# Tensor-engine order in the expert loop: next block's transposes split around the first down-projection group, and the PSUM preparation before the loop

A Trainium2 kernel in raw Bass, reviewed for correctness before it was run.

## The reference

~~~python
import jax, jax.numpy as jnp
from jax import lax
import numpy as np
D_MODEL = 1024
BATCH = 1
SEQ = 1024
DEPTH = 1
N_META = 16
BLOCK = 128
WINDOW = 128
NORM_EPS = 1e-6
SWA_HEADS = 8
SWA_KV_HEADS = 2
SWA_HEAD_DIM = 64
SWA_GROUP = SWA_HEADS // SWA_KV_HEADS
SWA_WIDTH = SWA_HEADS * SWA_HEAD_DIM
SWA_KV_WIDTH = SWA_KV_HEADS * SWA_HEAD_DIM
MLA_HEADS = 8
MLA_Q_LORA = 256
MLA_KV_LORA = 128
MLA_NOPE_DIM = 64
MLA_ROPE_DIM = 32
MLA_V_DIM = 64
MLA_QK_DIM = MLA_NOPE_DIM + MLA_ROPE_DIM
MLA_WIDTH = MLA_HEADS * MLA_V_DIM
ROPE_THETA = 10000.0
MIX_WIDTH = SWA_WIDTH + MLA_WIDTH
IN_SIZES = (SWA_WIDTH, SWA_KV_WIDTH, SWA_KV_WIDTH, MLA_Q_LORA, MLA_KV_LORA, MLA_ROPE_DIM)
IN_WIDTH = SWA_WIDTH + 2 * SWA_KV_WIDTH + MLA_Q_LORA + MLA_KV_LORA + MLA_ROPE_DIM
N_EXPERTS = 32
TOP_K = 4
D_FF = 1024
SWIGLU_LIMIT = 7.0
SWIGLU_ALPHA = 1.702
MOE_BLOCK = 128
kernel_name = "hymba_swa_mla_moe_encoder_block"
def rms_norm(x, g):
    xf = x.astype(jnp.float32)
    y = xf * lax.rsqrt(jnp.mean(xf * xf, axis=-1, keepdims=True) + NORM_EPS)
    return (y * g.astype(jnp.float32)).astype(x.dtype)
def alibi_slopes(n):
    return jnp.asarray(2.0 ** (-8.0 * np.arange(1, n + 1) / n), dtype=jnp.float32)
def apply_rope(x, pos):
    half = x.shape[-1] // 2
    inv = 1.0 / (ROPE_THETA ** (jnp.arange(half, dtype=jnp.float32) / half))
    ang = pos.astype(jnp.float32)[:, None] * inv[None, :]
    cos = jnp.cos(ang)[None, :, None, :]
    sin = jnp.sin(ang)[None, :, None, :]
    xf = x.astype(jnp.float32)
    x1, x2 = xf[..., :half], xf[..., half:]
    return jnp.concatenate([x1 * cos - x2 * sin, x1 * sin + x2 * cos], axis=-1).astype(x.dtype)
def sink_softmax(s, sink):
    m = jnp.maximum(jnp.max(s, axis=-1, keepdims=True), sink)
    p = jnp.exp(s - m)
    return p / (jnp.sum(p, axis=-1, keepdims=True) + jnp.exp(sink - m))
def _band_attend(q, k, v, dist, valid, slopes, sink):
    scale = SWA_HEAD_DIM ** -0.5
    s = jnp.einsum('bnqkgd,bnskd->bnkgqs', q, k, preferred_element_type=jnp.float32) * scale
    bias = -slopes.reshape(SWA_KV_HEADS, SWA_GROUP)[None, :, :, None, None] * dist[:, None, None].astype(jnp.float32)
    s = jnp.where(valid[:, None, None], s + bias, -jnp.inf)
    p = sink_softmax(s, sink.astype(jnp.float32).reshape(SWA_KV_HEADS, SWA_GROUP)[:, :, None, None])
    return jnp.einsum('bnkgqs,bnskd->bnqkgd', p.astype(v.dtype), v)
def windowed_gqa(q, k, v, sink):
    b, L = q.shape[0], q.shape[1]
    S = L - N_META
    nb = S // BLOCK
    slopes = alibi_slopes(SWA_HEADS)
    km, kr = k[:, :N_META], k[:, N_META:]
    vm, vr = v[:, :N_META], v[:, N_META:]
    qm = q[:, :N_META].reshape(b, 1, N_META, SWA_KV_HEADS, SWA_GROUP, SWA_HEAD_DIM)
    k_mb = jnp.concatenate([km, kr[:, :BLOCK]], axis=1)[:, None]
    v_mb = jnp.concatenate([vm, vr[:, :BLOCK]], axis=1)[:, None]
    d_r = N_META + jnp.arange(BLOCK)[None, :] - jnp.arange(N_META)[:, None]
    dist_m = jnp.concatenate([jnp.zeros((N_META, N_META), jnp.int32), d_r], axis=1)[None]
    valid_m = jnp.concatenate([jnp.ones((N_META, N_META), bool), d_r <= WINDOW], axis=1)[None]
    out_m = _band_attend(qm, k_mb, v_mb, dist_m, valid_m, slopes, sink)
    qr = q[:, N_META:].reshape(b, nb, BLOCK, SWA_KV_HEADS, SWA_GROUP, SWA_HEAD_DIM)
    def band(t_real, t_meta):
        tp = jnp.pad(t_real, ((0, 0), (BLOCK, BLOCK), (0, 0), (0, 0)))
        tp = tp.reshape(b, nb + 2, BLOCK, SWA_KV_HEADS, SWA_HEAD_DIM)
        win = jnp.concatenate([tp[:, :-2], tp[:, 1:-1], tp[:, 2:]], axis=2)
        meta = jnp.broadcast_to(t_meta[:, None], (b, nb, N_META, SWA_KV_HEADS, SWA_HEAD_DIM))
        return jnp.concatenate([meta, win], axis=2)
    qpos = jnp.arange(nb)[:, None] * BLOCK + jnp.arange(BLOCK)[None, :]
    kpos = (jnp.arange(nb)[:, None] - 1) * BLOCK + jnp.arange(3 * BLOCK)[None, :]
    d = jnp.abs(qpos[:, :, None] - kpos[:, None, :])
    in_range = (kpos >= 0) & (kpos < S)
    valid_w = (d <= WINDOW) & in_range[:, None, :]
    dist_r = jnp.concatenate([jnp.zeros((nb, BLOCK, N_META), d.dtype), d], axis=-1)
    valid_r = jnp.concatenate([jnp.ones((nb, BLOCK, N_META), bool), valid_w], axis=-1)
    out_r = _band_attend(qr, band(kr, km), band(vr, vm), dist_r, valid_r, slopes, sink)
    return jnp.concatenate([out_m.reshape(b, N_META, SWA_WIDTH), out_r.reshape(b, S, SWA_WIDTH)], axis=1)
def latent_attention(q_lat, kv_lat, k_rope, q_lat_g, w_q_up, kv_lat_g, w_kv_up, q_g, k_g):
    b, L = q_lat.shape[0], q_lat.shape[1]
    S = L - N_META
    nb = S // BLOCK
    pos = jnp.arange(L)
    q = (rms_norm(q_lat, q_lat_g) @ w_q_up).reshape(b, L, MLA_HEADS, MLA_QK_DIM)
    kv = (rms_norm(kv_lat, kv_lat_g) @ w_kv_up).reshape(b, L, MLA_HEADS, MLA_NOPE_DIM + MLA_V_DIM)
    k_nope, v = kv[..., :MLA_NOPE_DIM], kv[..., MLA_NOPE_DIM:]
    k = jnp.concatenate([k_nope, jnp.broadcast_to(k_rope[:, :, None, :], (b, L, MLA_HEADS, MLA_ROPE_DIM))], axis=-1)
    q = rms_norm(q, q_g)
    k = rms_norm(k, k_g)
    q = jnp.concatenate([q[..., :MLA_NOPE_DIM], apply_rope(q[..., MLA_NOPE_DIM:], pos)], axis=-1)
    k = jnp.concatenate([k[..., :MLA_NOPE_DIM], apply_rope(k[..., MLA_NOPE_DIM:], pos)], axis=-1)
    scale = MLA_QK_DIM ** -0.5
    def attend(qb):
        s = jnp.einsum('bqhd,bshd->bhqs', qb, k, preferred_element_type=jnp.float32) * scale
        p = jax.nn.softmax(s, axis=-1)
        return jnp.einsum('bhqs,bshd->bqhd', p.astype(v.dtype), v)
    out_m = attend(q[:, :N_META]).reshape(b, N_META, MLA_WIDTH)
    qr = q[:, N_META:].reshape(b, nb, BLOCK, MLA_HEADS, MLA_QK_DIM).transpose(1, 0, 2, 3, 4)
    out_r = lax.map(attend, qr)
    out_r = out_r.transpose(1, 0, 2, 3, 4).reshape(b, S, MLA_WIDTH)
    return jnp.concatenate([out_m, out_r], axis=1)
def clamped_swiglu(g, u):
    g = jnp.minimum(g, SWIGLU_LIMIT)
    u = jnp.clip(u, -SWIGLU_LIMIT, SWIGLU_LIMIT)
    return (u + 1.0) * (g * jax.nn.sigmoid(SWIGLU_ALPHA * g))
def moe_ffn(h, router_w, router_b, w_gate, b_gate, w_up, b_up, w_down, b_down):
    T, D = h.shape
    logits = jnp.dot(h, router_w, preferred_element_type=jnp.float32) + router_b.astype(jnp.float32)
    top_logit, top_idx = lax.top_k(logits, TOP_K)
    gate = jax.nn.softmax(top_logit, axis=-1)
    TK = T * TOP_K
    flat_e = top_idx.reshape(TK)
    flat_tok = jnp.repeat(jnp.arange(T, dtype=jnp.int32), TOP_K)
    flat_g = gate.reshape(TK)
    order = jnp.argsort(flat_e)
    se, stok, sg = flat_e[order], flat_tok[order], flat_g[order]
    counts = jnp.bincount(flat_e, length=N_EXPERTS)
    padded = (counts + MOE_BLOCK - 1) // MOE_BLOCK * MOE_BLOCK
    pad_end = jnp.cumsum(padded)
    pad_start = pad_end - padded
    start = jnp.cumsum(counts) - counts
    dest = pad_start[se] + jnp.arange(TK, dtype=jnp.int32) - start[se]
    n_blocks = (TK + N_EXPERTS * (MOE_BLOCK - 1)) // MOE_BLOCK
    P = n_blocks * MOE_BLOCK
    slot_tok = jnp.zeros((P,), jnp.int32).at[dest].set(stok)
    slot_gate = jnp.zeros((P,), jnp.float32).at[dest].set(sg)
    block_e = jnp.minimum(jnp.searchsorted(pad_end, jnp.arange(n_blocks) * MOE_BLOCK, side='right'), N_EXPERTS - 1)
    xs = h[slot_tok].reshape(n_blocks, MOE_BLOCK, D)
    def expert_block(args):
        xb, e = args
        g = xb @ w_gate[e] + b_gate[e]
        u = xb @ w_up[e] + b_up[e]
        return clamped_swiglu(g, u) @ w_down[e] + b_down[e]
    ys = lax.map(expert_block, (xs, block_e)).reshape(P, D)
    ys = (ys.astype(jnp.float32) * slot_gate[:, None]).astype(h.dtype)
    return jnp.zeros_like(h).at[slot_tok].add(ys)
def setup_inputs(seed: int = 0) -> dict:
    key = jax.random.key(seed)
    ks = jax.random.split(key, 24)
    f32 = jnp.float32
    def nrm(k, shape, scale):
        return jax.random.normal(k, shape, f32) * scale
    def gain(k, shape):
        return 1.0 + 0.05 * jax.random.normal(k, shape, f32)
    L = DEPTH
    return {
        "x": nrm(ks[0], (BATCH, SEQ, D_MODEL), 1.0),
        "meta_tokens": nrm(ks[1], (N_META, D_MODEL), 1.0),
        "attn_norm_g": gain(ks[2], (L, D_MODEL)),
        "w_in": nrm(ks[3], (L, D_MODEL, IN_WIDTH), D_MODEL ** -0.5),
        "swa_q_norm_g": gain(ks[4], (L, SWA_HEAD_DIM)),
        "swa_k_norm_g": gain(ks[5], (L, SWA_HEAD_DIM)),
        "swa_sink": nrm(ks[6], (L, SWA_HEADS), 0.5),
        "mla_q_lat_norm_g": gain(ks[7], (L, MLA_Q_LORA)),
        "w_mla_q_up": nrm(ks[8], (L, MLA_Q_LORA, MLA_HEADS * MLA_QK_DIM), MLA_Q_LORA ** -0.5),
        "mla_kv_lat_norm_g": gain(ks[9], (L, MLA_KV_LORA)),
        "w_mla_kv_up": nrm(ks[10], (L, MLA_KV_LORA, MLA_HEADS * (MLA_NOPE_DIM + MLA_V_DIM)), MLA_KV_LORA ** -0.5),
        "mla_q_norm_g": gain(ks[11], (L, MLA_QK_DIM)),
        "mla_k_norm_g": gain(ks[12], (L, MLA_QK_DIM)),
        "w_out": nrm(ks[13], (L, MIX_WIDTH, D_MODEL), MIX_WIDTH ** -0.5),
        "ffn_norm_g": gain(ks[14], (L, D_MODEL)),
        "router_w": nrm(ks[15], (L, D_MODEL, N_EXPERTS), D_MODEL ** -0.5),
        "router_b": nrm(ks[16], (L, N_EXPERTS), 0.01),
        "w_gate": nrm(ks[17], (L, N_EXPERTS, D_MODEL, D_FF), D_MODEL ** -0.5),
        "b_gate": nrm(ks[18], (L, N_EXPERTS, D_FF), 0.01),
        "w_up": nrm(ks[19], (L, N_EXPERTS, D_MODEL, D_FF), D_MODEL ** -0.5),
        "b_up": nrm(ks[20], (L, N_EXPERTS, D_FF), 0.01),
        "w_down": nrm(ks[21], (L, N_EXPERTS, D_FF, D_MODEL), D_FF ** -0.5),
        "b_down": nrm(ks[22], (L, N_EXPERTS, D_MODEL), 0.01),
    }
def reference(x, meta_tokens, attn_norm_g, w_in, swa_q_norm_g, swa_k_norm_g, swa_sink,
              mla_q_lat_norm_g, w_mla_q_up, mla_kv_lat_norm_g, w_mla_kv_up, mla_q_norm_g,
              mla_k_norm_g, w_out, ffn_norm_g, router_w, router_b, w_gate, b_gate, w_up, b_up,
              w_down, b_down):
    b, S, D = x.shape
    meta = jnp.broadcast_to(meta_tokens.astype(x.dtype)[None], (b, N_META, D))
    h = jnp.concatenate([meta, x], axis=1)
    L = h.shape[1]
    split_at = [int(i) for i in np.cumsum(IN_SIZES)[:-1]]
    for l in range(DEPTH):
        a = rms_norm(h, attn_norm_g[l])
        proj = a @ w_in[l]
        q_s, k_s, v_s, q_lat, kv_lat, k_rope = jnp.split(proj, split_at, axis=-1)
        q_s = rms_norm(q_s.reshape(b, L, SWA_HEADS, SWA_HEAD_DIM), swa_q_norm_g[l])
        k_s = rms_norm(k_s.reshape(b, L, SWA_KV_HEADS, SWA_HEAD_DIM), swa_k_norm_g[l])
        v_s = v_s.reshape(b, L, SWA_KV_HEADS, SWA_HEAD_DIM)
        y_a = windowed_gqa(q_s, k_s, v_s, swa_sink[l])
        y_b = latent_attention(q_lat, kv_lat, k_rope, mla_q_lat_norm_g[l], w_mla_q_up[l],
                               mla_kv_lat_norm_g[l], w_mla_kv_up[l], mla_q_norm_g[l], mla_k_norm_g[l])
        h = h + jnp.concatenate([y_a, y_b], axis=-1) @ w_out[l]
        m = rms_norm(h, ffn_norm_g[l]).reshape(b * L, D)
        h = h + moe_ffn(m, router_w[l], router_b[l], w_gate[l], b_gate[l], w_up[l], b_up[l],
                        w_down[l], b_down[l]).reshape(b, L, D)
    return h[:, N_META:]
_drawn_inputs = setup_inputs
def setup_inputs(seed=0):
    import zlib
    import numpy as np
    out = dict(_drawn_inputs(seed))
    spreads = {}
    factors = {'swa_sink': 3.428,
     'mla_q_lat_norm_g': 3.522,
     'mla_q_norm_g': 3.163,
     'mla_k_norm_g': 3.238,
     'b_gate': 8.0,
     'b_up': 8.0,
     'b_down': 8.0,
     'swa_k_norm_g': 2.69}
    for name, (base, spread) in spreads.items():
        noise = np.random.default_rng([zlib.crc32(name.encode()), seed]).standard_normal(out[name].shape)
        drawn = base * np.exp(spread * noise) if base else spread * noise
        out[name] = __import__('jax').numpy.asarray(drawn.astype(out[name].dtype))
    for name, factor in factors.items():
        out[name] = (out[name] * factor).astype(out[name].dtype)
    return out
~~~

## The kernel before

This version passed the check below.

Parts that the change does not touch are left out, as marked.

~~~python
from contextlib import ExitStack
import concourse.bass as bass
from concourse import mybir
F32 = mybir.dt.float32
I32 = mybir.dt.int32
U32 = mybir.dt.uint32
ALU = mybir.AluOpType
ACT = mybir.ActivationFunctionType
AX = mybir.AxisListType
P = 128
D = 1024
SEQ = 1024
META = 16
KEYS = SEQ + META
TILES = SEQ // P
MT = TILES
DC = D // P
EPS = 1e-6
SWA_HEADS, SWA_KV, HD = 8, 2, 64
PAIRS = SWA_HEADS // SWA_KV
BAND = 3 * P + META
MLA_HEADS, NOPE, ROPE, VD = 8, 64, 32, 64
QK = NOPE + ROPE
Q_LORA, KV_LORA = 256, 128
C_K, C_V, C_QL = 512, 640, 768
C_KVL, C_KR, C_END = 1024, 1152, 1184
PROJ = [(0, 512), (1024, C_END), (512, 1024)]
E, TOPK, FF = 32, 4, 1024
FC = FF // P
SLOTS = 176
WIDTHS = (124, 128, 132, 136, 144, 152, 160, SLOTS)
HALF = SLOTS // 2
GROUP = 8
ROUNDS = -(-SEQ // SLOTS)
MOST = (SEQ * TOPK - E) // SLOTS + E
BLOCKS = -(-MOST // GROUP) * GROUP
LEAST = -(-SEQ * TOPK // SLOTS)
LIMIT, ALPHA = 7.0, 1.702
# ... lines 39 to 46 left out
class Mem:
    def __init__(self, nc, ctx):
        self.nc, self.ctx = nc, ctx
    def sb(self, name, shape, dt=F32):
        return self.ctx.enter_context(self.nc.sbuf_tensor(name, shape, dt))
    def ps(self, name, shape):
        return self.ctx.enter_context(self.nc.psum_tensor(name, shape, F32))
    def sem(self, name):
        return self.ctx.enter_context(self.nc.semaphore(name))
# ... lines 56 to 62 left out
def project(nc, io, keep):
    with ExitStack() as ctx:
# ... lines 65 to 161 left out
        CONSTS = 16 * (len(consts) + len(gain_cols))
        with nc.Block() as block:
            @block.sync
            def _(sp):
                def load_x(t):
                    if t >= 3:
                        sp.wait_ge(xT_done, 2 * (t - 2))
                    src = io["meta_tokens"] if t == MT else io["x"][0, t * P:(t + 1) * P, :]
                    sp.dma_start(xt[0:rows(t), t % 3, :], src).then_inc(x_in[t % 3], 16)
                load_x(0)
                for k in range(DC):
# ... lines 173 to 183 left out
            def _(act):
                link = chain(act, act_own)
                with nc.allow_non_contiguous_dma(reason="gains to one per partition, a few KiB in all"):
                    act.dma_start(ident[:], io["ident"]).then_inc(ident_in, 16)
                    act.dma_start(g_attn[:], io["attn_norm_g"][0].rearrange("(k p) -> p k", p=P))\
                        .then_inc(g_attn_in, 16)
                def x_stats(t):
                    n = rows(t)
                    act.wait_ge(x_in[t % 3], 16 * (t // 3 + 1))
                    link(nc.scalar.activation(square[0:n, :], xt[0:n, t % 3, :], ACT.Square,
                                              accum_out=x_stat[0:n, t, 0:1]))
# ... lines 195 to 281 left out
            def _(dve):
# ... lines 283 to 329 left out
                for s in range(MT + 1):
# ... lines 331 to 360 left out
                    H = MLA_HEADS
# ... lines 362 to 389 left out
            def _(pe):
# ... lines 391 to 411 left out
                def transpose_x(t):
                    n = rows(t)
                    pe.wait_ge(x_normed, t + 1)
                    for b, freed in ((0, normT_lo), (1, normT_hi)):
                        if t >= 1:
                            pe.wait_ge(freed, t)
                        for k in range(4):
                            c = (4 * b + k) * P
                            last = nc.tensor.transpose(xT_bank[:, b, k * P:k * P + n],
                                                       xt[0:n, t % 3, c:c + P], ident[0:n, 0:n])
                        last.then_inc(xT_done, 1)
                pe.wait_ge(ident_in, 16)
                transpose_x(0)
                for s in range(-1, MT + 1):
# ... lines 426 to 440 left out
                    if s >= 0:
# ... lines 442 to 444 left out
                        for hf in range(2):
                            bank = start_job(s, f"kv{hf}")
                            nc.tensor.matmul(bank[0:n, :], latT[:, 2, 0:n], w_kvup[:, hf * 512:(hf + 1) * 512],
                                             start=True, stop=True).then_inc(job_done, 1)
                        for hf in range(2) if s < MT else ():
                            bank = start_job(s, f"q{hf}")
                            for k in range(2):
                                last = nc.tensor.matmul(bank[:, 0:4 * QK], latT[:, k, :],
                                                        w_qup[:, k, hf * 4 * QK:(hf + 1) * 4 * QK],
                                                        start=(k == 0), stop=(k == 1))
# ... lines 455 to 469 left out
def attend(nc, io, keep):
    UNITS = MLA_HEADS + SWA_HEADS
    with ExitStack() as ctx:
# ... lines 473 to 504 left out
        mla_qT, mla_kT, mla_v = keep["mla_qT"], keep["mla_kT"], keep["mla_v"]
        ident = keep["ident"]
        const_in = m.sem("const_in_a")
        w_out_in = m.sem("w_out_in")
# ... lines 509 to 533 left out
        for n in range(TILES * UNITS + 8):
# ... lines 535 to 537 left out
            if 0 < n <= TILES * UNITS:
# ... lines 539 to 541 left out
                dve_T.append(("unit", n - 1))
            if i == 9 and t < TILES:
                act_T.append(("meta", t))
            if i == 3 and t >= 1:
                act_T.append(("mixed", t - 1))
                dve_T.append(("mixed", t - 1))
            if i == 5 and t >= 1:
                fills.append(("out", t - 1))
        at_fill = {x: j for j, x in enumerate(fills)}
# ... lines 551 to 576 left out
        with nc.Block() as block:
# ... lines 578 to 607 left out
            def _(act):
# ... lines 609 to 611 left out
                for n in range(TILES * UNITS + 8):
                    t, i = divmod(n, UNITS)
                    u = n - 1
                    if 0 <= u < TILES * UNITS and u % UNITS < MLA_HEADS:
                        if u >= 2:
                            act.wait_ge(values_done, u - 1)
                        copy_T(("unit", u), probsT[:, u % 2, 0:4, :].rearrange("p k q -> p (k q)"), act_bank[:])
                    if i == 10 and t < TILES:
                        if t >= 1:
                            act.wait_ge(mla_done, t)
                        copy_T(("meta", t), meta_pT[:], act_bank[:, 0:P])
                    if i == 3 and t >= 1:
                        if t >= 2:
                            act.wait_ge(scores_done, at_fill["out", t - 2] + 1)
                        copy_T(("mixed", t - 1), mixedT[:, 0:4, :].rearrange("p k q -> p (k q)"), act_bank[:])
                    if i == 2 and t >= 1:
                        act.wait_ge(sink_diff, t)
                        nc.scalar.activation(sink_exp[:], sink_exp[:], ACT.Exp).then_inc(sink_done, 1)
# ... lines 630 to 634 left out
                    if i < MLA_HEADS:
                        act.wait_ge(max_ready, t * MLA_HEADS + i + 1)
                        if i == 0 and t >= 1:
                            act.wait_ge(mla_mixed, t)
                        nc.scalar.activation(meta_p[:, i * META:(i + 1) * META], meta_s[:, t % 2, i, :], ACT.Exp,
# ... lines 640 to 643 left out
                    else:
                        h = i - MLA_HEADS
                        w0, w1 = window(t)
                        act.wait_ge(band_ready, band_units(n))
                        if h == 0 and t >= 1:
                            act.wait_ge(swa_mixed, t)
                        nc.scalar.activation(probs[:, n % 2, 0:w1 - w0], biased[:, n % 2, 0:w1 - w0], ACT.Exp,
# ... lines 651 to 653 left out
            def _(dve):
# ... lines 655 to 666 left out
                for n in range(TILES * UNITS + 8):
                    t, i = divmod(n, UNITS)
                    if i == 6 and t >= 1:
                        j = at_fill["out", t - 1]
                        dve.wait_ge(resid_in[(t - 1) % 2], 16 * ((t - 1) // 2 + 1))
# ... lines 672 to 697 left out
                    if 0 <= u < TILES * UNITS:
# ... lines 699 to 707 left out
                        last.then_inc(dve_T_out, 1)
                    if i == 6 and t + 1 < TILES:
                        take_meta(t + 1)
                    if i == 11 and t < TILES:
                        dve.wait_ge(mla_done, t + 1)
                        dve.wait_ge(exp_done, t * UNITS + MLA_HEADS)
                        link(v.tensor_tensor(mla_inv[:], real_sum[:], meta_sum[:], ALU.add))
                        link(v.reciprocal(mla_inv[:], mla_inv[:]))
                        v.tensor_tensor(mixed[:, 512:1024].rearrange("p (h c) -> p h c", c=VD),
                                        mla_bank[:].rearrange("p (h c) -> p h c", c=VD),
                                        spread(mla_inv[:], VD), ALU.mult).then_inc(mla_mixed, 1)
                    if i == 1 and t >= 1:
                        dve.wait_ge(exp_done, t * UNITS)
                        v.tensor_tensor(sink_exp[:], sink[:], neg_band[:], ALU.add).then_inc(sink_diff, 1)
                    if i == 2 and t >= 1:
                        dve.wait_ge(sink_done, t)
                        dve.wait_ge(values_done, t * UNITS)
                        link(v.tensor_tensor(swa_inv[:], band_sum[:], sink_exp[:], ALU.add))
                        link(v.reciprocal(swa_inv[:], swa_inv[:]))
                        v.tensor_tensor(mixed[:, 0:512].rearrange("p (h c) -> p h c", c=HD),
                                        swa_bank[:].rearrange("p (h c) -> p h c", c=HD),
                                        spread(swa_inv[:], HD), ALU.mult).then_inc(swa_mixed, 1)
                    if i == 3 and t >= 1:
                        dve.wait_ge(dve_T_done, at_dve["mixed", t - 1] + 1)
                        if t >= 2:
# ... lines 733 to 735 left out
            def _(pe):
                def meta_scores(t):
                    if t >= 2:
                        pe.wait_ge(swa_mixed, t - 1)
                    for h in range(MLA_HEADS):
                        last = nc.tensor.matmul(swa_bank[:, h * META:(h + 1) * META], mla_qT[:, h, cols(t)],
                                                mla_kT[:, h, cols(MT)], start=True, stop=True)
                    last.then_inc(meta_done, 1)
                def scores(n):
                    t, i = divmod(n, UNITS)
                    j = at_fill["unit", n]
                    bank = score_bank[:, j % 2, :]
                    wait_fill_free(pe, j)
                    if i < MLA_HEADS:
                        for half in range(2):
                            last = nc.tensor.matmul(bank[:, half * 512:(half + 1) * 512], mla_qT[:, i, cols(t)],
                                                    mla_kT[:, i, half * 512:(half + 1) * 512], start=True, stop=True)
                    else:
                        g, pair = divmod(i - MLA_HEADS, PAIRS)
                        r = slice(g * HD, (g + 1) * HD)
                        for at, key, keys, _, _ in band_parts(t):
                            last = nc.tensor.matmul(bank[:, at:at + keys], swa_qT[r, pair, cols(t)],
                                                    swa_kT[r, key:key + keys], start=True, stop=True)
                    last.then_inc(scores_done, 1)
                def transpose_probs(n):
                    t, i = divmod(n, UNITS)
                    pe.wait_ge(exp_done, n + 1)
                    if i < MLA_HEADS:
                        if at_act["unit", n]:
                            pe.wait_ge(act_T_out, at_act["unit", n])
                        for k in range(4):
                            last = nc.tensor.transpose(act_bank[:, k * P:(k + 1) * P],
                                                       probs[:, n % 2, k * P:(k + 1) * P], ident[:])
                        last.then_inc(act_T_done, 1)
                    if at_dve["unit", n]:
                        pe.wait_ge(dve_T_out, at_dve["unit", n])
                    if i < MLA_HEADS:
                        for k in range(4):
                            last = nc.tensor.transpose(dve_bank[:, k * P:(k + 1) * P],
                                                       probs[:, n % 2, (4 + k) * P:(5 + k) * P], ident[:])
                    else:
                        for at, _, keys, _, slot in band_parts(t):
                            last = nc.tensor.transpose(dve_bank[0:keys, slot * P:(slot + 1) * P],
                                                       probs[:, n % 2, at:at + keys], ident[:])
                    last.then_inc(dve_T_done, 1)
                def values(n):
                    t, i = divmod(n, UNITS)
                    pe.wait_ge(dve_T_out, at_dve["unit", n] + 1)
                    if i < MLA_HEADS:
                        pe.wait_ge(act_T_out, at_act["unit", n] + 1)
                        if i == 0 and t >= 1:
                            pe.wait_ge(mla_mixed, t)
                        for k in range(DC):
                            last = nc.tensor.matmul(mla_bank[:, i * VD:(i + 1) * VD], probsT[:, n % 2, k, :],
                                                    mla_v[:, k, i, :], start=(i == 0 and k == 0), stop=False,
                                                    skip_group_check=True)
                    else:
                        h = i - MLA_HEADS
# ... lines 794 to 803 left out
                for n in range(TILES * UNITS + 8):
                    t, i = divmod(n, UNITS)
                    if i == 5 and t + 1 < TILES:
                        meta_scores(t + 1)
                    if t < TILES:
                        scores(n)
                    if 0 < n <= TILES * UNITS:
                        transpose_probs(n - 1)
                    if i == 9 and t < TILES:
                        pe.wait_ge(act_T_out, at_act["meta", t])
                        nc.tensor.transpose(act_bank[:, 0:P], meta_p[:], ident[:]).then_inc(act_T_done, 1)
                    if 1 < n <= TILES * UNITS + 1:
                        values(n - 2)
                    if i == 10 and t < TILES:
                        pe.wait_ge(act_T_out, at_act["meta", t] + 1)
                        if t == 0:
                            pe.wait_ge(v_meta_in, 16 * MLA_HEADS)
                        nc.tensor.matmul(mla_bank[:], meta_pT[:], v_meta[:].rearrange("p h c -> p (h c)"),
                                         start=False, stop=True, skip_group_check=True).then_inc(mla_done, 1)
                    if i == 3 and t >= 1:
                        pe.wait_ge(swa_mixed, t)
                        pe.wait_ge(mla_mixed, t)
                        for bank, out, done, key, c0 in ((act_bank, act_T_out, act_T_done, at_act["mixed", t - 1], 0),
                                                         (dve_bank, dve_T_out, dve_T_done, at_dve["mixed", t - 1], 4)):
                            pe.wait_ge(out, key)
                            for k in range(4):
                                c = (c0 + k) * P
                                last = nc.tensor.transpose(bank[:, k * P:(k + 1) * P], mixed[:, c:c + P], ident[:])
                            last.then_inc(done, 1)
                    if i == 5 and t >= 1:
                        j = at_fill["out", t - 1]
                        wait_fill_free(pe, j)
# ... lines 836 to 845 left out
def route(nc, io, keep):
    with ExitStack() as ctx:
# ... lines 848 to 884 left out
        count_bank = m.ps("count_bank", [P, 512])
        ident, gates, slot_i = keep["ident"], keep["gates"], keep["slot_i"]
        g_ffn_in = m.sem("g_ffn_in")
        const_in = m.sem("const_in_r")
# ... lines 889 to 912 left out
        with nc.Block() as block:
# ... lines 914 to 965 left out
            def _(dve):
# ... lines 967 to 1044 left out
                link(v.tensor_scalar(filled[:], filled[:], -float(SLOTS), None, ALU.add))
                link(v.tensor_scalar(width_no[:], filled[:], float(WIDTHS[0]), None, ALU.is_gt))
                for width in WIDTHS[1:-1]:
                    link(v.scalar_tensor_tensor(width_no[:], filled[:], float(width), width_no[:],
                                                ALU.is_gt, ALU.add))
                link(v.tensor_scalar(owner[:], owner[:], float(E), float(len(WIDTHS)), ALU.is_ge, ALU.mult))
                v.tensor_tensor(keep["width_i"][:], width_no[:], owner[:], ALU.add)
                link(v.tensor_copy(keep["blocks_i"][:], block_end[:, E - 1:E]))
            @block.tensor
            def _(pe):
                for t in range(TILES + 1):
                    if t < TILES:
                        pe.wait_ge(h_normed, t + 1)
                        for b, freed in ((0, normT_lo), (1, normT_hi)):
                            if t >= 1:
                                pe.wait_ge(freed, t)
                            for k in range(4):
                                c = (4 * b + k) * P
                                last = nc.tensor.transpose(xT_bank[:, b, k * P:(k + 1) * P],
                                                           normed[:, t % 2, c:c + P], ident[:])
                            last.then_inc(xT_done, 1)
                    if t >= 1:
# ... lines 1067 to 1077 left out
                nc.tensor.matmul(rank_bank[:, 0:TILES * E], tri[:], sel[:].rearrange("p t e -> p (t e)"),
                                 start=True, stop=False)
                nc.tensor.matmul(rank_bank[:, 0:TILES * E], ones[:], before[:, 0:TILES, :].rearrange("p t e -> p (t e)"),
                                 start=False, stop=True)
                nc.tensor.matmul(count_bank[:, 0:E], ones[:], before[:, TILES, :], start=True, stop=True)\
                    .then_inc(ranked, 1)
def experts(nc, io, keep):
    with ExitStack() as ctx:
        m = Mem(nc, ctx)
        HF = FF // 2
# ... lines 1088 to 1104 left out
        spare = m.sb("spare", [P, 8])
        g_bank = m.ps("g_bank", [P, 2, 512])
        u_bank = m.ps("u_bank", [P, 2, 512])
        act_bank = m.ps("act_bank_e", [P, 512])
        dve_bank = m.ps("dve_bank_e", [P, 512])
        down_bank = m.ps("down_bank", [P, 2, 512])
        ident = keep["ident"]
        gate_in = [m.sem(f"gate_in{i}") for i in range(2)]
        up_in = [m.sem(f"up_in{i}") for i in range(2)]
        down_in = [m.sem(f"down_in{i}") for i in range(2)]
        bias_in = m.sem("bias_in")
        slots_in = m.sem("slots_in")
        slots_seen = m.sem("slots_seen")
        spare_set = m.sem("spare_set")
        x_in = m.sem("x_in_e")
        x_done = [m.sem(f"x_done{i}") for i in range(2)]
        x_out = [m.sem(f"x_out{i}") for i in range(2)]
# ... lines 1122 to 1127 left out
        g_sig_ready = m.sem("g_sig_ready")
        hidden_ready = m.sem("hidden_ready")
        down_done = m.sem("down_done")
        down_read = m.sem("down_read")
        bias_set = m.sem("bias_set")
        y_stored = m.sem("y_stored")
        y_zero = m.sem("y_zero")
        with nc.Block() as block:
            @block.sync
            def _(sp):
                def expert_of(b):
                    return sp.value_load(keep["owner_i"][0:1, bass.ds(b, 1)], min_val=0, max_val=E - 1)
                def load_biases(e):
                    for i, name in enumerate(("b_gate", "b_up", "b_down")):
                        sp.dma_start(bias_rows[i * FC:(i + 1) * FC, :],
                                     io[name][bass.ds(e, 1), :].rearrange("one (f p) -> (one f) p", p=P))\
                            .then_inc(bias_in, 16)
                def load(e, b=None):
                    for half in range(2):
# ... lines 1147 to 1152 left out
                    for half in range(2):
                        c = slice(half * HF, (half + 1) * HF)
                        if b is not None:
                            sp.wait_ge(down_done, b * DC + 4 * (half + 1))
                        sp.dma_start(w_down[:, half], io["w_down"][bass.ds(e, 1), :, c]
                                     .rearrange("one (k p) n -> p (one k) n", p=P)).then_inc(down_in[half], 16)
                count = sp.value_load(keep["blocks_i"][0:1, 0:1], min_val=1, max_val=BLOCKS)
                first = expert_of(0)
# ... lines 1161 to 1174 left out
            def _(pool):
                def gather(b):
# ... lines 1177 to 1181 left out
                    for j in range(2):
                        pool.indirect_dma_start(
                            out=x_rows[:, j, :], out_offset=None, in_=io["rows"],
                            in_offset=bass.IndirectOffsetOnAxis(ap=slot_rows[:, j:j + 1], axis=0),
                            bounds_check=last_token, oob_is_err=False).then_inc(x_in, 16)
                count = pool.value_load(keep["blocks_i"][0:1, 0:1], min_val=1, max_val=BLOCKS)
                last_token = pool.to_reg(SEQ - 1)
# ... lines 1189 to 1209 left out
            def _(act):
                count = act.value_load(keep["blocks_i"][0:1, 0:1], min_val=1, max_val=BLOCKS)
                def x_copies(b):
                    for i in range(2):
                        act.wait_ge(x_done[0], b * 2 + (i + 1))
                        nc.scalar.copy(xT[:, 4 * i:4 * i + 2, :].rearrange("p k q -> p (k q)"),
                                       g_bank[:, i, 0:2 * SLOTS]).then_inc(x_out[0], 1)
                nc.scalar.copy(spare[:, 1:2], ident[:, 0:1]).then_inc(down_read, 2)
                nc.scalar.copy(spare[:, 0:1], ident[:, 0:1]).then_inc(y_out[0], 1)
                x_copies(0)
                def y_copy(turn, half):
# ... lines 1221 to 1223 left out
                with act.Fori(0, BLOCKS // GROUP) as group:
                    with act.If(group * GROUP < count):
                        with act.Fori(0, GROUP) as turn:
                            b = act.snap(group * GROUP + turn)
                            with act.If(b < count):
# ... lines 1229 to 1236 left out
                                for c in range(DC):
                                    act.wait_ge(down_done, b * DC + (c + 1))
                                    nc.scalar.activation(yT[:, c, :], down_bank[:, c % 2, 0:SLOTS], ACT.Identity,
                                                         bias=bias_down[:, c:c + 1]).then_inc(down_read, 1)
                                    if c == 5:
                                        act.wait_ge(y_stored, b * 16 + 16)
# ... lines 1243 to 1246 left out
            def _(dve):
                v = nc.vector
                count = dve.value_load(keep["blocks_i"][0:1, 0:1], min_val=1, max_val=BLOCKS)
                def x_copies(b):
                    for i in range(2):
                        dve.wait_ge(x_done[1], b * 2 + (i + 1))
                        if i == 0:
                            at = 2 * SLOTS
                            v.tensor_copy(bias_gu[:, 0:FC], u_bank[:, i, at:at + FC])
                            v.tensor_scalar(bias_gu[:, FC:2 * FC], u_bank[:, i, at + FC:at + 2 * FC], 1.0, None, ALU.add)
                            v.tensor_copy(bias_next[:], u_bank[:, i, at + 2 * FC:at + 3 * FC])
                        v.tensor_copy(xT[:, 4 * i + 2:4 * i + 4, :].rearrange("p k q -> p (k q)"),
                                      u_bank[:, i, 0:2 * SLOTS]).then_inc(x_out[1], 1)
                v.memset(spare[:, 2:3], 0.0).then_inc(gu_read, 2)
                v.memset(spare[:, 5:6], 0.0).then_inc(y_out[1], 1)
                v.memset(y_rows[:], 0.0)
                v.memset(yT[:], 0.0).then_inc(y_zero, 1)
                x_copies(0)
                def y_copy(turn, half):
                    dve.wait_ge(y_done[1], turn * 2 + (2 - half))
                    v.tensor_copy(y_rows[:, 1, half * 512:(half + 1) * 512], dve_bank[0:HALF, :])\
                        .then_inc(y_out[1], 1)
                with dve.Fori(0, BLOCKS // GROUP) as group:
                    with dve.If(group * GROUP < count):
                        with dve.Fori(0, GROUP) as turn:
                            b = dve.snap(group * GROUP + turn)
                            with dve.If(b < count):
                                dve.wait_ge(x_out[1], b * 2 + 2)
                                dve.wait_ge(down_read, b * DC + 2)
                                v.tensor_copy(bias_down[:], bias_next[:]).then_inc(bias_set, 1)
                                for f in range(FC + 1):
                                    if f < FC:
                                        dve.wait_ge(gu_done, b * FC + (f + 1))
                                        if f >= 2:
                                            dve.wait_ge(hidden_ready, b * FC + (f - 1))
                                        v.tensor_scalar(g_in[:, f % 2, :], g_bank[:, f % 2, 0:SLOTS], bias_gu[:, f:f + 1],
                                                        LIMIT, ALU.add, ALU.min).then_inc(g_ready, 1)
                                        v.tensor_scalar(u_in[:, f % 2, :], u_bank[:, f % 2, 0:SLOTS],
                                                        bias_gu[:, FC + f:FC + f + 1], 1.0 + LIMIT, ALU.add, ALU.min)\
                                            .then_inc(gu_read, 1)
                                    if f >= 1:
                                        s = f - 1
                                        dve.wait_ge(sig_ready, b * FC + f)
                                        v.tensor_tensor(g_sig[:, s % 2, :], g_in[:, s % 2, :], sig[:, s % 2, :], ALU.mult)\
                                            .then_inc(g_sig_ready, 1)
                                        dve.wait_ge(g_sig_ready, b * FC + f)
                                        v.scalar_tensor_tensor(hidden[:, s, :], u_in[:, s % 2, :], 1.0 - LIMIT, g_sig[:, s % 2, :],
                                                               ALU.max, ALU.mult).then_inc(hidden_ready, 1)
                                    if f == 2:
                                        y_copy(b, 1)
                                x_copies(b + 1)
                                dve.wait_ge(y_stored, b * 16 + 16)
                                y_copy(b, 0)
                        dve.nop()
                y_copy(count, 1)
            @block.tensor
            def _(pe):
                def transpose_x(b, last_b):
                    pe.wait_ge(x_in, b * 32 + 32)
                    pe.wait_ge(bias_in, b * 48 + 48)
                    for x in range(4):
                        i, reader = divmod(x, 2)
                        bank = (g_bank, u_bank)[reader]
                        if reader == 0 and last_b is not None:
                            pe.wait_ge(gu_read, last_b * FC + (FC + 1 + i))
                        for c in range(2):
                            for j in range(2):
                                at, k = (2 * c + j) * HALF, 2 * x + c
                                last = nc.tensor.transpose(bank[:, i, at:at + HALF], x_rows[:, j, k * P:(k + 1) * P],
                                                           ident[0:HALF, 0:HALF])
                        if x == 1:
                            at = 2 * SLOTS
                            last = nc.tensor.transpose(bank[:, i, at:at + 3 * FC], bias_rows[:],
                                                       ident[0:3 * FC, 0:3 * FC])
                        last.then_inc(x_done[reader], 1)
                def transpose_y(turn, half):
                    banks = (act_bank, dve_bank)
                    read = turn * DC + (1 if half else 5)
                    pe.wait_ge(down_read, read)
                    for j in range(2):
                        pe.wait_ge(y_out[j], turn * 2 + (2 - half))
                    for k in range(4):
                        if k == 3:
                            pe.wait_ge(down_read, read + 1)
                        for j, bank in enumerate(banks):
                            last = nc.tensor.transpose(bank[0:HALF, k * P:(k + 1) * P],
                                                       yT[:, 4 * half + k, j * HALF:(j + 1) * HALF], ident[:])
                            if k == 3:
                                last.then_inc(y_done[j], 1)
                def products(b, width):
                    n = width // 2
                    def taken(ap):
                        return ap.rearrange("p (j s) -> p j s", j=2)[:, :, 0:n]
                    for out in x_out:
                        pe.wait_ge(out, b * 2 + 2)
                    for f in range(FC):
                        half, c = divmod(f, FC // 2)
                        if c == 0:
                            pe.wait_ge(gate_in[half], b * 16 + 16)
                            pe.wait_ge(up_in[half], b * 16 + 16)
                        pe.wait_ge(gu_read, b * FC + (f + 1))
                        for w, bank in ((w_gate, g_bank), (w_up, u_bank)):
                            for k in range(DC):
                                last = nc.tensor.matmul(taken(bank[:, f % 2, 0:SLOTS]),
                                                        w[:, half, k, c * P:(c + 1) * P], taken(xT[:, k, :]),
                                                        start=(k == 0), stop=(k == DC - 1))
                        last.then_inc(gu_done, 1)
                        if f == 0:
                            transpose_y(b, 1)
                            pe.load(next_no, keep["width_i"][0:1, bass.ds(b + 1, 1)])
                    transpose_x(b + 1, b)
                    pe.wait_ge(hidden_ready, b * FC + (FC - 1))
                    for c in range(DC):
                        half, c4 = divmod(c, DC // 2)
                        if c4 == 0:
                            pe.wait_ge(down_in[half], b * 16 + 16)
                        pe.wait_ge(down_read, b * DC + (c + 1))
                        for k in range(FC):
                            if c == 0 and k == FC - 1:
                                pe.wait_ge(hidden_ready, b * FC + FC)
                            last = nc.tensor.matmul(taken(down_bank[:, c % 2, 0:SLOTS]),
                                                    w_down[:, half, k, c4 * P:(c4 + 1) * P], taken(hidden[:, k, :]),
                                                    start=(k == 0), stop=(k == FC - 1))
                        last.then_inc(down_done, 1)
                        if c == 4:
                            transpose_y(b, 0)
                for bank in (g_bank, u_bank, down_bank):
                    for i in range(2):
                        nc.tensor.matmul(bank[:, i, WIDTHS[0] // 2:SLOTS], ident[:], ident[:, 0:SLOTS - WIDTHS[0] // 2],
                                         start=True, stop=True)
                def choose(b, width_no, lo, hi):
                    if hi - lo == 1:
                        products(b, WIDTHS[lo])
                        return
                    mid = (lo + hi) // 2
                    with pe.If_lt(width_no, mid):
                        choose(b, width_no, lo, mid)
                    with pe.Else():
                        choose(b, width_no, mid, hi)
                    pe.nop()
                transpose_x(0, None)
                pe.wait_ge(y_zero, 1)
                count = pe.value_load(keep["blocks_i"][0:1, 0:1], min_val=1, max_val=BLOCKS)
                this_no, next_no = pe.alloc_register("this_no"), pe.alloc_register("next_no")
                pe.load(next_no, keep["width_i"][0:1, 0:1])
                with pe.Fori(0, BLOCKS // GROUP) as group:
                    with pe.If(group * GROUP < count):
                        with pe.Fori(0, GROUP) as turn:
                            b = pe.snap(group * GROUP + turn)
                            with pe.If(b < count):
                                pe.reg_mov(this_no, next_no)
                                choose(b, this_no, 0, len(WIDTHS))
                        pe.nop()
                transpose_y(count, 1)
def combine(nc, io, keep):
    with ExitStack() as ctx:
        m = Mem(nc, ctx)
        picked = m.sb("picked_c", [P, TILES, TOPK, D])
        acc = keep["h"]
        rows_in = [m.sem(f"rows_in{t}") for t in range(TILES)]
        added = m.sem("added")
        summed = m.sem("summed")
        out_stored = m.sem("out_stored")
        with nc.Block() as block:
            @block.sync
            def _(sp):
                for t in range(TILES):
                    sp.wait_ge(summed, t + 1)
                    sp.dma_start(io["out"][0, t * P:(t + 1) * P, :], acc[:, t, :]).then_inc(out_stored, 16)
                sp.wait_ge(out_stored, 16 * TILES)
            @block.gpsimd
            def _(pool):
                for t in range(TILES):
                    for k in range(TOPK):
                        pool.indirect_dma_start(
# ... lines 1422 to 1434 left out
def program(nc, io):
    with ExitStack() as ctx:
        m = Mem(nc, ctx)
        keep = {
            "ident": m.sb("ident_sb", [P, P]),
            "eps": m.sb("eps", [P, 1]),
            "act_own": m.sem("act_own_r"),
# ... lines 1442 to 1466 left out
def constants():
# ... lines 1468 to 1486 left out
    return {
        "ident": np.eye(P, dtype=f),
        "tri": (row < col).astype(f),
        "cos2": np.concatenate([cos, cos], 2),
        "sin2": np.concatenate([-sin, sin], 2),
        "band_bias": band,
        "inv_n": np.tile(inv_n, (P, 1)),
        "expert_no": np.tile(np.arange(E, dtype=f), (P, 1)),
        "block_no": np.tile(np.arange(BLOCKS + 1, dtype=f), (P, 1)),
        "token_no": (np.arange(TILES)[None, :] * P + np.arange(P)[:, None]).astype(np.int32),
    }
def kernel(**inputs):
# ... lines 1499 to 1503 left out
    for name, a in {**inputs, **constants()}.items():
# ... lines 1505 to 1508 left out
        io[name] = nc.dram_tensor("in_" + name, a.shape, mybir.dt.from_np(a.dtype), kind="ExternalInput").ap()
    io["out"] = nc.dram_tensor("out_y", (1, SEQ, D), F32, kind="ExternalOutput").ap()
    io["h"] = nc.dram_tensor("residual", (SEQ, D), F32).ap()
    io["rows"] = nc.dram_tensor("ffn_rows", (SEQ, D), F32).ap()
    io["y"] = nc.dram_tensor("expert_rows", ((BLOCKS + 1) * SLOTS, D), F32).ap()
    table = nc.dram_tensor("slot_token", ((BLOCKS + 2) * SLOTS, 1), I32).ap()
# ... lines 1515 to 1519 left out
~~~

## The change

The change fills the wait before the down projection of each expert block, where the tensor engine idles until the vector engine has produced the last hidden chunks. The next block's transposes are split into two pairs, and the first four products of down-projection column 0 run between them. The remaining products of that column then start chunk by chunk as `hidden` arrives. The preparatory matmuls that filled parts of the PSUM banks before the loop are dropped.

~~~diff
--- before.py
+++ after.py
@@ -1300,12 +1300,13 @@
                         dve.nop()
                 y_copy(count, 1)
             @block.tensor
             def _(pe):
-                def transpose_x(b, last_b):
-                    pe.wait_ge(x_in, b * 32 + 32)
-                    pe.wait_ge(bias_in, b * 48 + 48)
-                    for x in range(4):
+                def transpose_x(b, last_b, which=range(4)):
+                    if 0 in which:
+                        pe.wait_ge(x_in, b * 32 + 32)
+                        pe.wait_ge(bias_in, b * 48 + 48)
+                    for x in which:
                         i, reader = divmod(x, 2)
                         bank = (g_bank, u_bank)[reader]
                         if reader == 0 and last_b is not None:
                             pe.wait_ge(gu_read, last_b * FC + (FC + 1 + i))
@@ -1353,28 +1354,31 @@
                         last.then_inc(gu_done, 1)
                         if f == 0:
                             transpose_y(b, 1)
                             pe.load(next_no, keep["width_i"][0:1, bass.ds(b + 1, 1)])
-                    transpose_x(b + 1, b)
-                    pe.wait_ge(hidden_ready, b * FC + (FC - 1))
-                    for c in range(DC):
+                    def down(c, ks):
                         half, c4 = divmod(c, DC // 2)
-                        if c4 == 0:
-                            pe.wait_ge(down_in[half], b * 16 + 16)
-                        pe.wait_ge(down_read, b * DC + (c + 1))
-                        for k in range(FC):
-                            if c == 0 and k == FC - 1:
-                                pe.wait_ge(hidden_ready, b * FC + FC)
+                        if ks[0] == 0:
+                            if c4 == 0:
+                                pe.wait_ge(down_in[half], b * 16 + 16)
+                            pe.wait_ge(down_read, b * DC + (c + 1))
+                        for k in ks:
+                            if c == 0 and k >= 4:
+                                pe.wait_ge(hidden_ready, b * FC + (k + 1))
                             last = nc.tensor.matmul(taken(down_bank[:, c % 2, 0:SLOTS]),
                                                     w_down[:, half, k, c4 * P:(c4 + 1) * P], taken(hidden[:, k, :]),
-                                                    start=(k == 0), stop=(k == FC - 1))
-                        last.then_inc(down_done, 1)
+                                                    start=(k == 0), stop=(k == FC - 1), skip_group_check=True)
+                        if ks[-1] == FC - 1:
+                            last.then_inc(down_done, 1)
+                    transpose_x(b + 1, b, (0, 1))
+                    pe.wait_ge(hidden_ready, b * FC + 4)
+                    down(0, range(4))
+                    transpose_x(b + 1, b, (2, 3))
+                    down(0, range(4, FC))
+                    for c in range(1, DC):
+                        down(c, range(FC))
                         if c == 4:
                             transpose_y(b, 0)
-                for bank in (g_bank, u_bank, down_bank):
-                    for i in range(2):
-                        nc.tensor.matmul(bank[:, i, WIDTHS[0] // 2:SLOTS], ident[:], ident[:, 0:SLOTS - WIDTHS[0] // 2],
-                                         start=True, stop=True)
                 def choose(b, width_no, lo, hi):
                     if hi - lo == 1:
                         products(b, WIDTHS[lo])
                         return
~~~

## The check

The check is the build for the chip, then a run in the instruction-level simulator with its race detector on. The run must end, and the outputs must be finite and agree with the reference within bounds. The ways it can end:

A. it passes
B. a data race: two accesses to the same memory (SBUF, PSUM or DRAM) that nothing orders, a PSUM bank conflict among them
C. a semaphore race: a wait that different increments can meet, or an increment or clear that is not ordered with a wait and can change what the wait sees
D. deadlock or hang: instructions wait on each other for ever, whether the build finds the cycle, the simulator stops, or the run times out
E. NaN or inf turns up in an output or on the way
F. wrong values: finite, but they differ from the reference by more than the check allows
G. a read of memory that was never written or still holds another tile's data, or an access out of bounds
H. the build refuses the kernel: no space, an operand or instruction that the hardware rules do not allow, or a check of the builder such as low-precision accumulation
I. the chip stops the program with an error

## The review, before the run

**Transposes of block b+1.** `gu_read` starts at 2, so it equals b·8+2+(f+1) after chunk f of block b.
- Pieces 0 and 1 wait for b·8+9, so chunk 6 has been read from bank 0 of `g_bank` and `u_bank`.
- Pieces 2 and 3 wait for b·8+10, so chunk 7 has been read from bank 1.
- Pieces 1 and 3 have no wait of their own, but each follows piece 0 or 2 in the same call. DVE increments only after its `u_bank` read.
- `if 0 in which` keeps the `x_in` and `bias_in` waits on the first pair, and pieces 2 and 3 read the same `x_rows` later in PE order.
- `x_done` still receives two increments per reader per block in the same order, so `x_copies` is unaffected.

**Hidden chunks.** `pe.wait_ge(hidden_ready, b * FC + 4)` covers k=0..3. Each k≥4 of column 0 waits for b·8+k+1. Columns 1 to 7 follow k=7, so all eight chunks are ready. The next block rewrites `hidden` only after its own `gu_done`, which follows these reads on PE.

**Down bank.** Column 0 waits for `down_read` ≥ b·8+1. With the initial 2, that means b·8−1 reads, so column 6 of the previous block has left bank 0. One `down_done` increment per column remains, at `ks[-1] == FC - 1`.

**Split accumulation group.** The transposes between the two halves go to `g_bank` and `u_bank`. They are separate banks, so `first_mm` there clears no written-bits in `down_bank`. `start` is true only at k=0. `skip_group_check=True` is already used in `attend`.

**Deadlock.** Pieces 2 and 3 now also come after the `down_in[0]` and `down_read` waits.
- The `down_read` value was already required by `transpose_y(b, 1)` at f=0.
- `w_down` for block b is gated by `down_done` of block b−1.
- DVE finishes hidden chunk 7 before `x_copies(b + 1)`, so the second half of column 0 does not depend on a copy that waits for PE.
- The `sp`, `pool` and part of the `act` bodies are not shown, but no sensible order there closes a cycle.

**The removed fill: least trust.** Readers take `0:SLOTS` while `taken(...)` writes only n columns of each 88. At n=62, columns 62..87 and 150..175 are not written by the products.
- `g_bank` and `u_bank`: each `transpose_x` writes columns 0..351 of both banks in each, before the products. Every column read has a finite value written through the same tensor.
- `down_bank`: nothing in `experts` now writes those columns until a wide enough block comes, yet ACT reads `down_bank[:, c % 2, 0:SLOTS]`. If the memory were untouched it would hold NaN.

The eight banks are not untouched. `attend` uses `score_bank` (four banks), `act_bank`, `dve_bank`, `mla_bank` and `swa_bank`, eight in all. MLA scores fill 2×512 columns of both score slots, and the transposes fill 4×128 columns of the act and dve banks. `mla_bank[:]` is written whole, and eight heads of 64 fill `swa_bank`. All of this is on 128 partitions and finite.

The stale columns therefore carry finite numbers into `yT`. A transpose keeps each column in its own output row, so they end in rows of unused slots that `combine` should not pick up.

The remaining danger is a simulator that treats those bytes as still owned by the earlier tensor. These are raw PSUM tensors over the same memory rather than released tiles, so a refusal seems less likely than acceptance. The phases are separate `nc.Block()`s, whose ordering the passing version already relied on.

**Numerics.** The k order per column is unchanged, so the valid columns keep their sums.

Chances: A 0.64, B 0.03, C 0.02, D 0.04, E 0.07, F 0.02, G 0.15, H 0.02, I 0.01.

Forecast: A

## The result

The version read memory that it had not written, or went out of bounds.

~~~text
RuntimeError: Attempt to read data for psum tensor down_bank (id: 17) accessed memory that's potentially conflicting with
  - mla_bank (line 53, 
~~~

## The repair

A later version passed the same check. Against the failing version:

~~~diff
--- before.py
+++ after.py
@@ -1349,41 +1349,40 @@
                         for w, bank in ((w_gate, g_bank), (w_up, u_bank)):
                             for k in range(DC):
                                 last = nc.tensor.matmul(taken(bank[:, f % 2, 0:SLOTS]),
                                                         w[:, half, k, c * P:(c + 1) * P], taken(xT[:, k, :]),
                                                         start=(k == 0), stop=(k == DC - 1))
                         last.then_inc(gu_done, 1)
                         if f == 0:
                             transpose_y(b, 1)
                             pe.load(next_no, keep["width_i"][0:1, bass.ds(b + 1, 1)])
-                    def down(c, ks):
+                    transpose_x(b + 1, b, (0, 1))
+                    pe.wait_ge(hidden_ready, b * FC + (FC - 1))
+                    for c in range(DC):
                         half, c4 = divmod(c, DC // 2)
-                        if ks[0] == 0:
-                            if c4 == 0:
-                                pe.wait_ge(down_in[half], b * 16 + 16)
-                            pe.wait_ge(down_read, b * DC + (c + 1))
-                        for k in ks:
-                            if c == 0 and k >= 4:
-                                pe.wait_ge(hidden_ready, b * FC + (k + 1))
+                        if c4 == 0:
+                            pe.wait_ge(down_in[half], b * 16 + 16)
+                        pe.wait_ge(down_read, b * DC + (c + 1))
+                        for k in range(FC):
+                            if c == 0 and k == FC - 1:
+                                pe.wait_ge(hidden_ready, b * FC + FC)
                             last = nc.tensor.matmul(taken(down_bank[:, c % 2, 0:SLOTS]),
                                                     w_down[:, half, k, c4 * P:(c4 + 1) * P], taken(hidden[:, k, :]),
-                                                    start=(k == 0), stop=(k == FC - 1), skip_group_check=True)
-                        if ks[-1] == FC - 1:
-                            last.then_inc(down_done, 1)
-                    transpose_x(b + 1, b, (0, 1))
-                    pe.wait_ge(hidden_ready, b * FC + 4)
-                    down(0, range(4))
-                    transpose_x(b + 1, b, (2, 3))
-                    down(0, range(4, FC))
-                    for c in range(1, DC):
-                        down(c, range(FC))
+                                                    start=(k == 0), stop=(k == FC - 1))
+                        last.then_inc(down_done, 1)
+                        if c == 0:
+                            transpose_x(b + 1, b, (2, 3))
                         if c == 4:
                             transpose_y(b, 0)
+                for bank in (g_bank, u_bank, down_bank):
+                    for i in range(2):
+                        nc.tensor.matmul(bank[:, i, WIDTHS[0] // 2:SLOTS], ident[:], ident[:, 0:SLOTS - WIDTHS[0] // 2],
+                                         start=True, stop=True)
                 def choose(b, width_no, lo, hi):
                     if hi - lo == 1:
                         products(b, WIDTHS[lo])
                         return
                     mid = (lo + hi) // 2
                     with pe.If_lt(width_no, mid):
                         choose(b, width_no, lo, mid)
                     with pe.Else():
                         choose(b, width_no, mid, hi)
~~~

## Why

The fault is the deletion of the three-bank fill before the loop:

`nc.tensor.matmul(bank[:, i, WIDTHS[0] // 2:SLOTS], ident[:], ident[:, 0:SLOTS - WIDTHS[0] // 2],`

ScalarE reads every column of a down-projection result, whatever the block's width: `nc.scalar.activation(yT[:, c, :], down_bank[:, c % 2, 0:SLOTS], ...)`. That is 176 columns. At every width below 176 the products write fewer. `taken` views the 176 columns as two halves of 88 and keeps the first `n = width // 2` of each. At width 124, n is 62, so columns 62..87 and 150..175 get no product. Only width 176 closes both gaps.

The deleted matmul wrote columns 62..175 of each bank once, before the loop. It covered both gaps at the smallest width, and so at every width. Later products write only columns of the same tensor, so one fill was enough.

Without the fill, no printed line of `experts` writes all the gap columns of `down_bank` until a full-width block has run; a wider block closes only part of them. The bytes there were last written through an earlier PSUM tensor. The message points to one: it calls the memory that the read of `down_bank` accessed potentially conflicting with `mla_bank`. The "line 53" it gives for `mla_bank` is, counting from the printed `class Mem`, the `return` in `Mem.ps`. That call enters the tensor into the `ExitStack` of `attend`. The stack closes when `attend` ends, and the memory then goes to other tensors. By the code the old contents were finite, but they did not belong to `down_bank`, and the read was refused.

`g_bank` and `u_bank` do not have this gap. Before each block's products, `transpose_x` writes columns 0..351 of both halves of each bank, on 128 partitions. By the code, their share of the fill is not needed to define the columns that DVE reads.

In the repair, the restored `for bank in (g_bank, u_bank, down_bank):` loop removes the fault, and by the code it is the `down_bank` part of it that does so. This cures the read rather than hiding it. Every byte that ScalarE reads now has a value written through `down_bank`, and the filler ends in columns beyond each half's n.

The rest of the repair drops `down(c, ks)` and `skip_group_check=True`, waits for `hidden_ready` at `b * FC + (FC - 1)` again, and puts `transpose_x(b + 1, b, (2, 3))` after column 0. None of this changes which columns of `down_bank` are written, so it does not bear on the message. The `which` argument stays in `transpose_x`, so splitting the transposes in two is compatible with a pass.

The smallest repair that the code points to is to put back the fill for `down_bank` alone and keep the split column 0 (not run).

The evidence leaves several things open. The message is cut off after `mla_bank`, so other tensors may be listed. The instruction that read, and the block and column at which the run stopped, are not shown; that it was the ScalarE read follows from the code. Nor does any run show whether the split accumulation of column 0 would have passed once the read was defined.

## On a chip

No harm on a chip is shown. The Trainium skill's page "PSUM — Partial Sum Buffer" says that nothing resets PSUM data within a process, so ScalarE would read whatever earlier instructions left there, and the transposes carry each such column of `yT` into its own row, past the first n rows of its half. That nothing uses those rows rests on slot and combine lines that are left out, and no chip run is shown.

## The review in hindsight

The review found the right place and worked out the right columns: "nothing in `experts` now writes those columns until a wide enough block comes, yet ACT reads `down_bank[:, c % 2, 0:SLOTS]`." It gave G 0.15 and forecast A.

The step that went wrong was: "These are raw PSUM tensors over the same memory rather than released tiles, so a refusal seems less likely than acceptance." It judged it likelier that finite bytes left by `attend` would count as written, and that a raw tensor would have no owner.

Two places in the code spoke against that. `Mem.ps` enters each tensor into an `ExitStack`, and each phase opens its own with `with ExitStack() as ctx:`. So `mla_bank` was released before `down_bank` existed, and the two are different tensors on reused memory. The deleted fill also covered exactly `WIDTHS[0] // 2:SLOTS`, the span from the first to the last column that the narrowest products leave open. With no write through `down_bank` to replace it, its removal left the gap columns of the read with no writer of their own.

The separation of `g_bank` and `u_bank` from `down_bank` was right: the transposes cover the former, and nothing shown covers the gap columns of the latter before a narrow block's read.

## What to carry to other kernels

When a change deletes an initialisation, list every reader of that buffer and find, for each column it reads, a write through the same tensor that comes first at the narrowest width. Finite values left by an earlier tensor on the same memory do not count as written: the simulator refused such a read here. Variable-width writers paired with a full-width reader need this check bank by bank, since one bank may be covered by other writes and its neighbour may not.
